# The SSM input regroup in `u_out`: moving the projected `u` block from channel-major to chunk-position-major layout by direct SBUF-to-SBUF DMAs

A Trainium2 kernel in Tile, reviewed for correctness before it was run.

## The reference

~~~python
import math
import jax, jax.numpy as jnp
from jax import lax
import numpy as np
D_MODEL = 1024
BATCH = 1
SEQ = 512
DEPTH = 2
N_MIXERS = 2
N_HEADS = 16
HEAD_DIM = D_MODEL // N_HEADS
Q_BLOCK = 128
SSM_GROUP = 16
N_GROUPS = D_MODEL // SSM_GROUP
STATE = 64
D_FF = ((8 * D_MODEL // 3 + 127) // 128) * 128
CONV_W = 3
N_ATTN = (DEPTH + 1) // 2
N_SSM = DEPTH // 2
EPS = 1e-6
DT_MIN = 1e-3
DT_MAX = 1e-1
kernel_name = "hybrid_stickbreak_s5_convffn_adaln"
def rms_norm(x, g):
    xf = x.astype(jnp.float32)
    y = xf * lax.rsqrt(jnp.mean(xf * xf, axis=-1, keepdims=True) + EPS)
    return (y * g.astype(jnp.float32)).astype(x.dtype)
def modulate(h, shift, scale):
    return h * (1 + scale[:, None, :]) + shift[:, None, :]
def stick_breaking_attention(h, w_qkv, w_o):
    b, s, d = h.shape
    q, k, v = jnp.split(h @ w_qkv, 3, axis=-1)
    to_heads = lambda t: t.reshape(b, s, N_HEADS, HEAD_DIM).transpose(0, 2, 1, 3)
    q, k, v = to_heads(q), to_heads(k), to_heads(v)
    kf = k.astype(jnp.float32)
    vf = v.astype(jnp.float32)
    n_blk = s // Q_BLOCK
    qb = q.reshape(b, N_HEADS, n_blk, Q_BLOCK, HEAD_DIM).transpose(2, 0, 1, 3, 4)
    key_pos = jnp.arange(s)
    scale = HEAD_DIM ** -0.5
    def block(args):
        q_blk, blk_idx = args
        q_pos = blk_idx * Q_BLOCK + jnp.arange(Q_BLOCK)
        z = jnp.einsum('bhqd,bhkd->bhqk', q_blk.astype(jnp.float32), kf) * scale
        mask = key_pos[None, :] < q_pos[:, None]
        log_beta = jax.nn.log_sigmoid(z)
        log_1mb = jnp.where(mask, jax.nn.log_sigmoid(-z), 0.0)
        suffix = lax.cumsum(log_1mb, axis=3, reverse=True) - log_1mb
        w = jnp.where(mask, jnp.exp(log_beta + suffix), 0.0)
        o = jnp.einsum('bhqk,bhkd->bhqd', w, vf)
        return o.astype(h.dtype)
    o = lax.map(block, (qb, jnp.arange(n_blk)))
    o = o.transpose(1, 0, 3, 2, 4).reshape(b, s, d)
    return o @ w_o
def s5_ssm(h, w_in, a_re, a_im, log_dt, b_re, b_im, c_re, c_im, d_skip, w_glu, b_glu, w_o):
    b, s, d = h.shape
    u = h @ w_in
    uf = u.astype(jnp.float32)
    ug = uf.reshape(b, s, N_GROUPS, SSM_GROUP)
    lam = lax.complex(a_re.astype(jnp.float32), a_im.astype(jnp.float32))
    dt = jnp.exp(log_dt.astype(jnp.float32))[:, None]
    lam_bar = jnp.exp(lam * dt)
    b_mat = lax.complex(b_re.astype(jnp.float32), b_im.astype(jnp.float32))
    b_bar = ((lam_bar - 1) / lam)[..., None] * b_mat
    bu = jnp.einsum('gph,bsgh->bsgp', b_bar, ug.astype(jnp.complex64))
    a_seq = jnp.broadcast_to(lam_bar, (1, s, N_GROUPS, STATE))
    def combine(e1, e2):
        a1, x1 = e1
        a2, x2 = e2
        return a2 * a1, a2 * x1 + x2
    _, states = lax.associative_scan(combine, (a_seq, bu), axis=1)
    c_mat = lax.complex(c_re.astype(jnp.float32), c_im.astype(jnp.float32))
    y = jnp.einsum('ghp,bsgp->bsgh', c_mat, states).real.reshape(b, s, d)
    y = (y + d_skip.astype(jnp.float32) * uf).astype(h.dtype)
    z = jax.nn.gelu(y)
    g = z * jax.nn.sigmoid(z @ w_glu + b_glu)
    return g @ w_o
def conv_ffn(h, w_up, conv_w, conv_b, w_down):
    up = h @ w_up
    up = lax.conv_general_dilated(
        up, conv_w[:, None, :], window_strides=(1,), padding=[(CONV_W - 1, 0)],
        dimension_numbers=('NWC', 'WIO', 'NWC'), feature_group_count=2 * D_FF) + conv_b
    gate, val = jnp.split(up, 2, axis=-1)
    return (jax.nn.silu(gate) * val) @ w_down
def setup_inputs(seed: int = 0) -> dict:
    key = jax.random.key(seed)
    ks = iter(jax.random.split(key, 40))
    nrm = lambda shape, std: jax.random.normal(next(ks), shape, jnp.float32) * std
    D, G, P, H, F = D_MODEL, N_GROUPS, STATE, SSM_GROUP, D_FF
    n_idx = jnp.arange(P, dtype=jnp.float32)
    inp = {}
    inp["x"] = nrm((BATCH, SEQ, D), 1.0)
    inp["c"] = nrm((BATCH, D), 1.0)
    inp["norm_mix"] = 1.0 + nrm((DEPTH, D), 0.02)
    inp["norm_ffn"] = 1.0 + nrm((DEPTH, D), 0.02)
    inp["w_mod"] = nrm((DEPTH, D, 6 * D), 0.5 * D ** -0.5)
    inp["b_mod"] = nrm((DEPTH, 6 * D), 0.02)
    inp["w_qkv"] = nrm((N_ATTN, D, 3 * D), D ** -0.5)
    inp["w_o_attn"] = nrm((N_ATTN, D, D), D ** -0.5)
    inp["w_in_ssm"] = nrm((N_SSM, D, D), D ** -0.5)
    inp["a_re"] = -0.5 + nrm((N_SSM, G, P), 0.01)
    inp["a_im"] = math.pi * n_idx + nrm((N_SSM, G, P), 0.01)
    inp["log_dt"] = jax.random.uniform(next(ks), (N_SSM, G), jnp.float32,
                                       math.log(DT_MIN), math.log(DT_MAX))
    inp["b_re"] = nrm((N_SSM, G, P, H), (2 * H) ** -0.5)
    inp["b_im"] = nrm((N_SSM, G, P, H), (2 * H) ** -0.5)
    inp["c_re"] = nrm((N_SSM, G, H, P), (2 * P) ** -0.5 * 4.0)
    inp["c_im"] = nrm((N_SSM, G, H, P), (2 * P) ** -0.5 * 4.0)
    inp["d_skip"] = nrm((N_SSM, D), 1.0)
    inp["w_glu"] = nrm((N_SSM, D, D), D ** -0.5)
    inp["b_glu"] = nrm((N_SSM, D), 0.02)
    inp["w_o_ssm"] = nrm((N_SSM, D, D), D ** -0.5)
    inp["w_up"] = nrm((DEPTH, D, 2 * F), D ** -0.5)
    inp["conv_w"] = nrm((DEPTH, CONV_W, 2 * F), CONV_W ** -0.5)
    inp["conv_b"] = nrm((DEPTH, 2 * F), 0.02)
    inp["w_down"] = nrm((DEPTH, F, D), F ** -0.5)
    inp["norm_out"] = 1.0 + nrm((D,), 0.02)
    inp["w_fin"] = nrm((D, 2 * D), 0.5 * D ** -0.5)
    inp["b_fin"] = nrm((2 * D,), 0.02)
    return inp
def reference(x, c, norm_mix, norm_ffn, w_mod, b_mod, w_qkv, w_o_attn, w_in_ssm,
              a_re, a_im, log_dt, b_re, b_im, c_re, c_im, d_skip, w_glu, b_glu, w_o_ssm,
              w_up, conv_w, conv_b, w_down, norm_out, w_fin, b_fin):
    c_act = jax.nn.silu(c)
    for i in range(DEPTH):
        mod = c_act @ w_mod[i] + b_mod[i]
        sh1, sc1, g1, sh2, sc2, g2 = jnp.split(mod, 6, axis=-1)
        h = modulate(rms_norm(x, norm_mix[i]), sh1, sc1)
        j = i // N_MIXERS
        if i % N_MIXERS == 0:
            y = stick_breaking_attention(h, w_qkv[j], w_o_attn[j])
        else:
            y = s5_ssm(h, w_in_ssm[j], a_re[j], a_im[j], log_dt[j], b_re[j], b_im[j],
                       c_re[j], c_im[j], d_skip[j], w_glu[j], b_glu[j], w_o_ssm[j])
        x = x + g1[:, None, :] * y
        h = modulate(rms_norm(x, norm_ffn[i]), sh2, sc2)
        x = x + g2[:, None, :] * conv_ffn(h, w_up[i], conv_w[i], conv_b[i], w_down[i])
    fin = c_act @ w_fin + b_fin
    sh, sc = jnp.split(fin, 2, axis=-1)
    return modulate(rms_norm(x, norm_out), sh, sc)
_drawn_inputs = setup_inputs
def setup_inputs(seed=0):
    import zlib
    import numpy as np
    out = dict(_drawn_inputs(seed))
    spreads = {}
    factors = {'norm_mix': 8.0,
     'norm_ffn': 7.087,
     'a_re': 64.0,
     'b_im': 2.688,
     'c_im': 2.677,
     'b_glu': 64.0,
     'conv_b': 7.45,
     'norm_out': 8.333,
     'b_re': 2.978,
     'c_re': 2.949,
     'b_fin': 2.902}
    for name, (base, spread) in spreads.items():
        noise = np.random.default_rng([zlib.crc32(name.encode()), seed]).standard_normal(out[name].shape)
        drawn = base * np.exp(spread * noise) if base else spread * noise
        out[name] = __import__('jax').numpy.asarray(drawn.astype(out[name].dtype))
    for name, factor in factors.items():
        out[name] = (out[name] * factor).astype(out[name].dtype)
    return out
~~~

## The kernel before

This version passed the check below.

Parts that the change does not touch are left out, as marked.

~~~python
import math
from contextlib import ExitStack, contextmanager
import concourse.bass as bass
import concourse.tile as tile
from concourse import mybir
F32 = mybir.dt.float32
F32R = mybir.dt.float32r
BF16 = mybir.dt.bfloat16
I32 = mybir.dt.int32
AF = mybir.ActivationFunctionType
ALU = mybir.AluOpType
PSUM = bass.MemoryType.PSUM
DRAM = bass.MemoryType.DRAM
P = 128
T = 512
D = 1024
KD = D // P
F = 2816
NF = F // P
NH = 16
HD = 64
NG = 64
NPAIR = NG // 2
GROUPS = (8, 8, 6)
CH = 8
NC = T // CH
EPS = 1e-6
NW = 5
MIDK = 1
STATK = 0
HEADK = 6
HEADS = (1, 2)
HEADB = (3, 2)
HEADW = (4, 8, 11, 13)
UPRE = 12
NACC = 6
NIDLE = (7, 4, 4)
USTG = (6, 7)
BGU = 2
PACE = 12.0
NHOLD = 2
APIN = 7
FILL = (4, 7, 10, 14)
FILL0 = (8, 10, 12, 14)
FILL7 = (6, 9, 12, 15)
TST = (0, 2, 3)
FINK = 5
FINV = 1
FINA = 8
FINS = 8
FINT = 1
FINL = 1
FORD = (0, 1, 2, 3, 4, 5, 6, 7)
FINC = 512
NGLU = 5
NU = 4
NPRE = 3
KPRE = 5
NWT = 4
MIDN = 2
TAIL = 3
DUP = 's'
QK = 'kq'
BGA = 5
ZM = ((1, 0), (1, 1), (3, 0), (3, 1))
OMB = 9
TAUX = 7
_COLS = [("c0", KD), ("norm_mix", 2 * KD), ("norm_ffn", 2 * KD), ("b_mod", 96), ("norm_out", KD),
         ("b_fin", 16), ("b_glu", KD), ("conv_w", 2 * 3 * 2 * NF), ("conv_b", 2 * 2 * NF),
         ("d_skip", KD), ("log_dt", NPAIR), ("a_re", NPAIR), ("a_im", NPAIR)]
_OFF = {}
# ... lines 72 to 75 left out
NSMALL = _n
NMOD = _OFF["conv_w"]
OUT_SHAPE = (2, D * T // 2)
# ... lines 79 to 81 left out
def _trunk(ctx, tc, I, out, tap):
    nc = tc.nc
    V, S, G, PE, SP = nc.vector, nc.scalar, nc.gpsimd, nc.tensor, nc.sync
    def pool(name, bufs=1, **kw):
        return ctx.enter_context(tc.tile_pool(name=name, bufs=bufs, **kw))
# ... lines 87 to 94 left out
    def bank(p=None, name="ps"):
        p = p or mm
        return p.tile([P, 512], F32, tag="b", name=name)
    x = [xp.tile([P, T], F32, tag=f"x{k}", name=f"x{k}") for k in range(KD)]
    small = cp.tile([P, NSMALL], F32, tag="small", name="small")
    consts = cp.tile([P, 272], F32, tag="consts", name="consts")
    gctx = ExitStack()
    gvp = gctx.enter_context(tc.tile_pool(name="gemv", bufs=1, side="right"))
    cact = gvp.tile([P, D], F32, tag="cact", name="cact")
    crow = wp.tile([P, D], F32, tag="wraw", bufs=3, name="crow")[0:1, :]
    SP.dma_start(crow, I["c"])
    for k in range(KD):
        SP.dma_start(x[k], I["xT"][k * P:(k + 1) * P, :])
    ident = consts[:, 0:128]
    maskf = consts[:, 128:256]
    delta = consts[:, 256:272]
    ones = cp.tile([P, P], F32, tag="ones", name="ones")
    V.memset(ones, 1.0)
    epst = cp.tile([P, 1], F32, tag="epst", name="epst")
    V.memset(epst, EPS)
    maskb = cp.tile([P, T], BF16, tag="maskb", name="maskb")
    def sm(name, i=0, n=KD):
        o = _OFF[name] + i
        return small[:, o:o + n]
    pin = {"head": []}
    line = {}
    def follow(eng, fn):
# ... lines 122 to 124 left out
    def load_w(src, n=D, name="w", own=None, lined=False):
        raw = wp.tile([P, D], F32, tag="wraw", bufs=3, name=name + "_r")
        if isinstance(own, list):
            pin["load"] = SP.dma_start(raw, src)
            cols = slice(0, D // 2), slice(D // 2, D)
            for q, cs in enumerate(cols):
# ... lines 131 to 134 left out
        if own:
            wh, wl = (own.tile([P, D], F32R, tag=name + g, name=name + g) for g in ("_h", "_l"))
        else:
            wh = wp.tile([P, D], F32R, tag="wH", bufs=NW, name=name + "_h")
            wl = wp.tile([P, D], F32R, tag="wL", bufs=NW, name=name + "_l")
        pin["load"] = SP.dma_start(raw[:, :n], src)
        order = follow if lined else lambda eng, fn: fn()
        order("S", lambda: S.activation(wh[:, :n], raw[:, :n], AF.Copy))
        pin["split"] = order("V", lambda: V.tensor_tensor(wl[:, :n], raw[:, :n], wh[:, :n].bitcast(F32), ALU.subtract))
        return wh, wl
    def mm3(ps, lhs, rhs, start, stop, pinned=False):
# ... lines 146 to 151 left out
    def head_w(srcs, nm):
        hx = ExitStack()
        own = hx.enter_context(tc.tile_pool(name=f"hw{nm}", bufs=1, side="right", reuse_waits="tile"))
# ... lines 155 to 159 left out
    raw = cp.tile([P, 112], F32, tag="modraw", name="modraw")
    mod = cp.tile([P, 112], F32, tag="mod", name="mod")
    G.memset(raw, 0.0)
    def gemv_step(col, pinned=True, w=None, load=True, lined=False):
        if w is None:
            w = gvp.tile([P, D], F32, tag="wg", bufs=2, name=f"wg{col}")
        if load:
            SP.dma_start(w, I["w_modT"][col * P:(col + 1) * P, :])
        mul = lambda: V.scalar_tensor_tensor(w, w, 1.0, cact, ALU.mult, ALU.mult, accum_out=raw[:, col:col + 1])
        ins = follow("V", mul) if lined else mul()
# ... lines 170 to 191 left out
    def scale_of(name, l, base):
        a = cp.tile([P, KD], F32, tag=f"A{name}{l}", name=f"A{name}{l}")
        V.scalar_tensor_tensor(a, mod[:, base:base + KD], 1.0, sm(name, l * KD), ALU.add, ALU.mult)
        return a
    HALF = (slice(0, T // 2), slice(T // 2, T))
    FULL = slice(0, T)
    def new_acc():
        return np_.tile([P, T], F32, tag="acc", bufs=1, name="acc")
    def acc_sq(acc, k, cr=FULL):
        if k == 0:
            S.activation(acc[:, cr], x[0][:, cr], AF.Square)
        else:
            sq = np_.tile([P, T], F32, tag="sq", bufs=2, name="sq")
            S.activation(sq[:, cr], x[k][:, cr], AF.Square)
            V.tensor_tensor(acc[:, cr], acc[:, cr], sq[:, cr], ALU.add)
    def rstd_new(acc):
        return dict(acc=acc, ps=bank(aux, "stat"), dg=np_.tile([P, T], F32, tag="dg", bufs=1, name="dg"), bc={})
    def pe_pin(ins):
        tc.keep_in_program_order(ins)
    def sqrt_table():
        warm = np_.tile([P, 64], F32, tag="warm", bufs=1, name="warm")[:, 0:1]
        tc.keep_in_program_order(S.activation(warm, ones[:, 0:1], AF.Sqrt))
    def rstd_y(R, cr, pinned=False, more=(), between=lambda: None):
# ... lines 215 to 224 left out
        v, sd, y, t = (np_.tile([P, 4], F32, tag=g, bufs=2, name=g)[:, :t1 - t0] for g in ("nv", "nsd", "ny", "ntm"))
# ... lines 226 to 245 left out
    def new_h():
        hh = [hp_.tile([P, T], F32R, tag=f"hH{k}", name=f"hH{k}") for k in range(KD)]
        hl = [hp_.tile([P, T], F32R, tag=f"hL{k}", name=f"hL{k}") for k in range(KD)]
        return hh, hl
    def half_cols(ap, cr):
        return ap.rearrange("p (j c) -> p j c", j=CH)[:, :, cr.start // CH:cr.stop // CH]
    def norm_tile(h, k, bc, a, b, cr=FULL, pinned=False, first=None, mid=None):
        n = cr.stop - cr.start
        t = np_.tile([P, T], F32, tag="nt1", bufs=2, name="nt1")[:, :n]
        u = np_.tile([P, T], F32, tag="nt2", bufs=1, name="nt2")[:, :n]
        for part in HALF if cr == FULL and isinstance(bc, dict) else (cr,):
            src = bc[part.start] if isinstance(bc, dict) else bc
            pin["nt"] = V.tensor_tensor(t[:, part.start - cr.start:part.stop - cr.start], x[k][:, part], src[:, part], ALU.mult)
        hh, hl = h[0][k][:, cr], h[1][k][:, cr]
        hf = hh.bitcast(F32)
        keep = pe_pin if pinned else lambda ins: None
        keep(pin["nt"])
        if first:
            first()
# ... lines 265 to 271 left out
        keep(dve)
        pin["head"].append([act, aff, dve])
    def head_mm(R, h, a, b, hd):
        pin["head"] = []
        todo = [(k, HALF[0]) for k in range(HEADK)] + [(k, HALF[1]) for k in range(HEADK)] + [(k, FULL) for k in range(HEADK, KD)]
        made = 0
# ... lines 278 to 288 left out
    def behind_head(pins=None):
        with ExitStack() as st:
            for ins in pin["head"][-1] if pins is None else pins:
                st.enter_context(tc.issue_after(ins.ins))
            yield
    def resid(mt, ps, gate, cr, acc2, perm, lined=False):
        xs, pv = x[mt][:, cr], ps[:, cr]
        if perm:
            xs = xs.rearrange("p (c j) -> p j c", j=CH)
            pv = half_cols(ps, cr)
        add = lambda: V.scalar_tensor_tensor(xs, pv, gate, xs, ALU.mult, ALU.add)
# ... lines 300 to 302 left out
    def out_proj(wsrc, rhs, gcol, acc2, nm, tail=TAIL, perm=False, n=D, after=lambda: None, part=(), last=None, head=None, getw=None, step=lambda: None, early={}):
# ... lines 304 to 335 left out
        if head:
            pin["hw"] = head_w(*head)
        sqrt_table()
        R = rstd_new(acc2)
# ... lines 340 to 359 left out
    def ffn(l, R, prep=None, last=None, hook=lambda: None):
# ... lines 361 to 364 left out
        with ExitStack() as fc:
            fp = fc.enter_context(tc.tile_pool(name=f"ffn{l}", bufs=1, reuse_waits="tile"))
# ... lines 367 to 381 left out
            def conv(i, s, ps):
                mt = s * NF + i
                ca = fp.tile([P, T], F32, tag=f"ca{s}", bufs=2, name=f"ca{s}")
# ... lines 385 to 391 left out
            def unit_out(i, j, pss, nxt=lambda: None):
# ... lines 393 to 396 left out
                m = fp.tile([P, T], F32, tag="gm", bufs=1, name="gm")
                follow("V", lambda: V.tensor_tensor(m, cg, cv, ALU.mult))
                nxt()
                gh = fp.tile([P, T], F32R, tag=f"gH{j}", name=f"gH{i}")
                gl = fp.tile([P, T], F32R, tag=f"gL{j}", name=f"gL{i}")
# ... lines 402 to 413 left out
            for gi, gn in enumerate(GROUPS):
# ... lines 415 to 418 left out
                if gi == 0:
                    hx, ws = pin["hw"]
                    hd = [(q, s, ws[2 * q + s], bank(name=f"up{l}_{q}_{s}")) for q in range(2) for s in range(2)]
                    head_mm(R, h, a, b, [q[2:] for q in hd])
                    hx.close()
                    for q in range(4):
                        with behind_head(pin["head"][HEADW[q]]):
                            split_next(False)
                    pin["prep"] = [pin["split"]]
                    for q in range(2):
                        gs.append(unit_out(q, q, [hd[2 * q + s][3] for s in range(2)]))
# ... lines 430 to 458 left out
    def attention(acc, late):
        with ExitStack() as av_, ExitStack() as ac:
            vp = av_.enter_context(tc.tile_pool(name="attnv", bufs=1, reuse_waits="tile"))
            otile = lambda i, nm: vp.tile([P, T], F32, tag=f"o{i}", name=nm)
            wgs = vp.tile([P, 4, D], F32, tag="vn", name="wgs")
            def wload(v, k):
                c = mcol(0, v, k)
                pe_pin(SP.dma_start(wgs[:, (2 * k + 1 - v) % 4, :], I["w_modT"][c * P:(c + 1) * P, :]))
            wload(1, 0)
            SP.dma_start(consts, I["consts"])
            SP.dma_start(small[:, :NMOD], I["small"][:, :NMOD])
            wload(0, 0)
            a = cp.tile([P, KD], F32, tag="Amix0", name="Amix0")
            def loads(k):
                for v in (1, 0):
                    wload(v, k)
                raw = wp.tile([P, D], F32, tag="wraw", bufs=3, name=f"wv{k}_r")
                pin["load"] = SP.dma_start(raw, I["w_v"][k * P:(k + 1) * P, :])
                pe_pin(pin["load"])
                return raw
            def high(k):
                w = [wp.tile([P, D], F32R, tag=f"w{g.upper()}", bufs=NW, name=f"wv{k}_{g}") for g in "hl"]
# ... lines 481 to 496 left out
            R = rstd_new(acc)
            R["bc"] = {0: bank(aux, "rbc"), T // 2: bank(name="rbc")}
            rb = np_.tile([P, T], F32, tag="sq", bufs=2, name="rb")
# ... lines 500 to 512 left out
            raw0 = wp.tile([P, D], F32, tag="wraw", bufs=3, name="wv0_r")
            pe_pin(SP.dma_start(raw0, I["w_v"][0:P, :]))
            wv0 = [wp.tile([P, D], F32R, tag=f"w{g.upper()}", bufs=NW, name=f"wv0_{g}") for g in "hl"]
            def high0(q):
# ... lines 517 to 530 left out
            raws = {1: loads(1)}
            SP.dma_start(small[:, NMOD:], I["small"][:, NMOD:])
            raws[2] = loads(2)
            for q, cr in enumerate(HALF):
# ... lines 535 to 540 left out
            for k in range(1, KD):
# ... lines 542 to 553 left out
                w = nxt[0]
            last_load = pin["load"]
            G.memset(maskb[:, :T - P], 0.0)
            G.tensor_scalar(maskb[:, T - P:], maskf, -1.0, 1.0, ALU.mult, ALU.add)
            vn = vp.tile([P, 4, D], F32, tag="vn", name="vn")
# ... lines 559 to 566 left out
            warm = np_.tile([P, 64], F32, tag="warm", bufs=1, name="warm")[:, 0:1]
            pe_pin(S.activation(warm, ones[:, 0:1], AF.Sigmoid))
            ap = ac.enter_context(tc.tile_pool(name="attn", bufs=1, reuse_waits="tile"))
            kz = [[ap.tile([P, T], F32R, tag=f"kz{b}{h2}", name=f"kz{b}{h2}") for h2 in range(2)] for b in range(2)]
# ... lines 571 to 573 left out
            with behind_head([last_load]):
                SP.dma_start(sV[0:1, :].rearrange("o (a b) -> (o a) b", a=16), kz[0][0][HD:HD + 16, :D // 16].bitcast(F32))
            vs = [otile(i, f"vs{i}") for i in range(8)]
            for i in range(8):
                nb, tt = divmod(i, 4)
                SP.dma_start(sV[1 + tt * P:1 + (tt + 1) * P, nb * 512:(nb + 1) * 512], vn[:, tt, nb * 512:(nb + 1) * 512])
            for i in range(8):
                nb, tt = divmod(i, 4)
                SP.dma_start(vs[i], sV[tt * P:(tt + 1) * P, nb * 512:(nb + 1) * 512])
            for i in range(8):
                nb, tt = divmod(i, 4)
# ... lines 585 to 590 left out
            def proj(pr):
                units, r = [], [None, None]
                qk[pr] = r
                def unit(s, w, ps, k):
# ... lines 595 to 598 left out
                    if s:
                        kl = kz[pr % 2]
                        st = [ap.tile([P, T], F32R, tag=g, bufs=2, name=f"{g}{pr}") for g in ("kA", "kB")]
                    else:
                        st = [np_.tile([P, T], F32, tag=g, bufs=2, name=f"q_{g}{pr}").bitcast(F32R) for g in ("sq", "nt1")]
                    for h2, (t, own, other) in enumerate(((st[0], lo, hi), (st[1], hi, lo))):
                        S.activation(t[own], ps[own], AF.Copy)
                        if s:
                            if DUP == "d":
                                SP.dma_start(t[other], t[own])
                            elif DUP == "s":
                                S.activation(t[other], ps[own], AF.Copy)
# ... lines 611 to 622 left out
            def z_row(pr, i):
# ... lines 624 to 635 left out
                for h2 in range(2):
                    om = ap.tile([P, T], F32, tag="om", bufs=OMB, name="om")
                    S.activation(om[:, :n], zs[h2][:, :n], AF.Sigmoid, scale=-scale)
                    pin["scan"] = V.tensor_tensor_scan(om[:, :n][:, ::-1], om[:, :n][:, ::-1], maskb[:, T - n:][:, ::-1], 1.0, ALU.mult, ALU.max)
                    wts[pr][h2][i] = om
            wT = {}
            def t_grp(pr, gi):
                js = ((0,), (1,), (2, 3))[gi]
                for h2 in range(2):
# ... lines 645 to 652 left out
                    t = ap.tile([P, T], F32, tag="wT", bufs=NWT, name="wT")
# ... lines 654 to 724 left out
            window(7, wo_units(range(KPRE), range(3)), FILL7)
            with behind_head([pin["scan"]]):
                bg(4, False)
            early = {mt: load_w(wsrc(mt), name=f"wo{mt}") for mt in (3, 4)}
# ... lines 729 to 733 left out
            R = out_proj(wsrc, list(zip(oh, ol)), mcol(0, 2, 0), acc2, "wo", part=[(w, ps, 7) for w, ps in part], early=early,
                         head=([up_src(0, q, s) for q in range(2) for s in range(2)], "upo"))
        return R
    sB = dram.tile([8, P, 2, 512], F32, tag="sB", name="sB")
    sC = dram.tile([8, P, 8, P], F32, tag="sC", name="sC")
    sT = dram.tile([8, P, 8, P], F32, tag="sT", name="sT")
    sR = dram.tile([8, P, 2, 256], F32, tag="sR", name="sR")
    sL = dram.tile([2, 8, NPAIR * P], F32, tag="sL", name="sL")
    decay = cp.tile([P, NPAIR], F32, tag="decay", name="decay")
    def ssm_prep(fc):
        pp = fc.enter_context(tc.tile_pool(name="prep", bufs=1, reuse_waits="tile"))
        E = G
# ... lines 746 to 754 left out
        def gen():
            pw = pp.tile([P, 2, 9, NPAIR], F32, tag="pw", name="pw")
            npi = pp.tile([P, 9, NPAIR], F32, tag="npi", name="npi")
            fr, fi = (pp.tile([P, NPAIR], F32, tag=g, name=g) for g in ("fr", "fi"))
            tc1 = ExitStack()
            pt_ = tc1.enter_context(tc.tile_pool(name="prept", bufs=1, reuse_waits="tile"))
            def v32(tag, n=NPAIR, dt=F32):
                return pt_.tile([P, n], dt, tag=tag, name=tag)
            def expo(dst, src):
                xx, k, r, p = (v32(f"e{q}") for q in range(4))
                ki = v32("eki", dt=I32)
                MAGIC = 12582912.0
# ... lines 767 to 785 left out
            NA = 9
            an, k, co, si = (pt_.tile([P, NA, NPAIR], F32, tag=g, name=g) for g in ("an", "sk", "co", "si"))
            for q in range(NA):
                V.tensor_scalar(an[:, q, :], ph, float(1 << q), None, ALU.mult)
            MAGIC = 12582912.0
# ... lines 791 to 807 left out
            tmp, tmp2 = (pt_.tile([P, 3, NPAIR], F32, tag=g, name=g) for g in ("c1", "c2"))
# ... lines 809 to 828 left out
            lf = pt_.tile([P, 2, 8, NPAIR], F32, tag="lf", name="lf")
            lt1, lt2 = (pt_.tile([P, 8, NPAIR], F32, tag=g, name=g) for g in ("lt1", "lt2"))
# ... lines 831 to 833 left out
            def lf_out():
# ... lines 835 to 837 left out
                lt = pt_.tile([P, 4, P], F32, tag="lt", name="lt")
                S.activation(lt.rearrange("p m n -> p (m n)"), pt, AF.Copy)
                SP.dma_start(sL.rearrange("r (s a) (q n) -> (a q) (r s) n", s=2, n=P), lt)
            HP = NPAIR // 2
            for hb in range(2):
                ps_ = slice(hb * HP, (hb + 1) * HP)
                tb = pt_.tile([P, 2, HP, NC], F32, tag="tb", name="tb")
                tt = pt_.tile([P, 2, HP, 32], F32, tag="tt", name="tt")
# ... lines 846 to 859 left out
            pb = tc2.enter_context(tc.tile_pool(name="prepb", bufs=1, reuse_waits="tile"))
            kza = pb.tile([P, 2, 112 + P], F32, tag="kz", name="kz")
            bda = pb.tile([P, 2, 2, 4, 32], F32, tag="bd", name="bd")
            E.memset(kza[:, :, :112], 0.0)
            E.memset(bda, 0.0)
            t1 = pb.tile([P, 4 * 144], F32, tag="t1", name="t1")
            t2 = pb.tile([P, 4 * 144], F32, tag="t2", name="t2")
            bb = pb.tile([P, 2, NPAIR, 16], F32, tag="bb", name="bb")
            ball = pb.tile([P, 2, NPAIR, 16], F32, tag="bl", name="ball")
            for ri in range(2):
                SP.dma_start(ball[:, ri].rearrange("p a b -> p (a b)"), I[("b_re", "b_im")[ri]])
            def v3(t):
                return t[:, :512].rearrange("p (q o) -> p q o", o=16)
            cmul(bb[:, 0], bb[:, 1], ball[:, 0], ball[:, 1], bcast(fr, 16), bcast(fi, 16), v3(t1), v3(t2))
            def direct(bi, bd, cl):
# ... lines 875 to 881 left out
                for j in range(8):
                    SP.dma_start(sT[bi].rearrange("(h j) g c -> j g h c", j=8)[j], kz[:, 112 - 16 * j:240 - 16 * j])
            def held(out, in_):
                tc.keep_in_program_order(SP.dma_start(out, in_))
            def load_bl(bi):
                lam = pb.tile([P, 2, 512], F32, tag="lam", name="lam")
                bt = pb.tile([P, 2, 512], F32, tag="bt", name="bt")
# ... lines 889 to 893 left out
            def cl_out(bi, cl):
                for ri in range(2):
                    for g2 in range(2):
                        held(sC[bi, ri * 64:ri * 64 + 64].rearrange("n (q g) c -> g n q c", g=2)[g2],
                             cl[g2 * 64:g2 * 64 + 64, ri, :, 1:, :].rearrange("n q a h -> n q (a h)"))
            owe = None
            nxt = load_bl(0)
            for bi in range(8):
                qs = slice(bi * 4, bi * 4 + 4)
                if owe:
                    cl_out(bi - 1, owe[2])
                bc = pb.tile([P, 2, 4, 16], F32, tag="bc", name="bc")
                for ri in range(2):
                    held(bc[:, ri].rearrange("p a b -> p (a b)"), I[("c_re", "c_im")[ri]][:, bi * 64:(bi + 1) * 64])
                bl = pb.tile([P, 2, 512], F32, tag="bl", name="bl")
                lam, bt = nxt
                cmul(bl[:, 0], bl[:, 1], lam[:, 0], lam[:, 1], bt[:, 0], bt[:, 1], t1[:, :512], t2[:, :512])
                yield
                held(sB[bi].rearrange("p r n -> p (r n)"), bl.rearrange("p r n -> p (r n)"))
                if bi < 7:
                    nxt = load_bl(bi + 1)
                if owe:
                    direct(*owe)
                cl = pb.tile([P, 2, 4, 9, 16], F32, tag="cl", name="cl")
                def v4(t):
                    return t[:, :4 * 144].rearrange("p (q a h) -> p q a h", q=4, a=9)
                def cpv(ap):
                    v = ap[:, :, qs].rearrange("p a q -> p q a")
                    return v.rearrange("p q (a o) -> p q a o", o=1).to_broadcast([P, 4, 9, 16])
                def cv(ri):
                    return bc[:, ri].rearrange("p q (o h) -> p q o h", o=1).to_broadcast([P, 4, 9, 16])
                E.tensor_tensor(v4(t1), cv(0), cpv(pw[:, 0]), ALU.mult)
                E.tensor_tensor(v4(t2), cv(1), cpv(npi), ALU.mult)
                E.tensor_tensor(cl[:, 0], v4(t1), v4(t2), ALU.add)
                E.tensor_tensor(v4(t1), cv(0), cpv(npi), ALU.mult)
                E.tensor_tensor(v4(t2), cv(1), cpv(pw[:, 0]), ALU.mult)
                E.tensor_tensor(cl[:, 1], v4(t1), v4(t2), ALU.subtract)
                bd = bda[:, bi % 2]
                for g2 in range(2):
                    rr = slice(g2 * 64, g2 * 64 + 64)
                    E.tensor_copy(bd[rr, :, :, g2 * 16:g2 * 16 + 16], bb[rr, :, qs, :])
                owe = bi, bd, cl
                yield
            cl_out(7, owe[2])
            direct(*owe)
            tc2.close()
        g = gen()
        def step():
            try:
                with behind_head(), behind_head(pin["prep"]):
                    next(g)
                return True
            except StopIteration:
                return False
        return step
    sU = dram.tile([8, CH, P, NC], F32, tag="sU", name="sU")
    sV = dram.tile([T + 1, D], F32, tag="sV", name="sV")
    def ssm(R):
        b = mod[:, mcol(1, 0, 0):mcol(1, 0, 0) + KD]
        a = scale_of("norm_mix", 1, mcol(1, 1, 0))
        h = new_h()
        with ExitStack() as zc:
            zp = zc.enter_context(tc.tile_pool(name="ssz", bufs=1, reuse_waits="tile"))
            zf = [zp.tile([P, T], F32, tag=f"z{k}", name=f"z{k}") for k in range(KD)]
            blk = [dict() for _ in range(8)]
            with ExitStack() as sc:
                tp = sc.enter_context(tc.tile_pool(name="sst", bufs=1, reuse_waits="tile"))
                def load_scan(bi):
                    d = blk[bi]
                    d["B"] = tp.tile([P, 2, 512], F32, tag="pB", bufs=2, name="pB")
                    d["R"] = tp.tile([P, 2, 256], F32, tag="pR", bufs=2, name="pR")
                    for g, src in (("B", sB), ("R", sR)):
                        follow("P", lambda: SP.dma_start(d[g].rearrange("p r n -> p (r n)"), src[bi].rearrange("p r n -> p (r n)")))
                def load_out(bi):
                    d = blk[bi]
                    d["T"] = tp.tile([P, 8, P], F32, tag="pT", bufs=2, name="pT")
                    d["C"] = tp.tile([P, 8, P], F32, tag="pC", bufs=2, name="pC")
                    for g, src in (("T", sT), ("C", sC)):
                        follow("P", lambda: SP.dma_start(d[g].rearrange("p r n -> p (r n)"), src[bi].rearrange("p r n -> p (r n)")))
                for bi in range(2):
                    load_scan(bi)
                for bi in range(2):
                    load_out(bi)
                hx, ws = pin["hw"]
                hd = [(ws[bi], bank(name=f"u{bi}")) for bi in range(4)]
                head_mm(R, h, a, b, hd)
                hx.close()
                sp = sc.enter_context(tc.tile_pool(name="ssm", bufs=1, reuse_waits="tile"))
                dense = []
                def run(n):
                    for q in range(min(n, len(dense))):
                        dense.pop(0)()
                def mm(*q, **kw):
                    pe_pin(PE.matmul(*q, **kw))
                def u_out(bi, ps):
                    d = blk[bi]
                    ut = sp.tile([P, CH, NC], F32, tag="ut", bufs=2, name="ut")
                    S.activation(ut, ps.rearrange("p (c j) -> p j c", j=CH), AF.Copy)
                    S.dma_start(sU[bi].rearrange("j p c -> p j c"), ut)
                    u = d["u"] = sp.tile([P, 8, NC], F32, tag="u", bufs=NU, name="u")
                    pin["u"] = SP.dma_start(u.rearrange("p g c -> p (g c)"), sU[bi].rearrange("j (h g) c -> h j (g c)", g=8))
                for bi in range(4):
                    u_out(bi, hd[bi][1])
                u_loads = pin["u"]
                bg(2)
                rhos = [sp.tile([P, 4, NC], F32, tag=f"rho{q}", name=f"rho{q}") for q in range(2)]
                sts = [sp.tile([P, 8, NC], F32, tag=f"st{q}", name=f"st{q}") for q in range(2)]
                for q in range(2):
                    V.memset(rhos[q][:, :, 0:1], 0.0)
                    V.memset(sts[q][:, :, 0:1], 0.0)
                def st_scan(bi):
                    d = blk[bi]
                    u = d["u"]
                    rho = rhos[bi % 2]
                    S.activation(rho[:, :, 1:], decay[:, bi * 4:bi * 4 + 4].rearrange("p (q o) -> p q o", o=1).to_broadcast([P, 4, NC - 1]), AF.Copy)
                    pv = bank(aux, name=f"pv{bi}")
                    for q in range(4):
                        for ri in range(2):
                            for g2 in range(2):
                                mm(pv[g2 * 64:g2 * 64 + 64, ri * 256 + q * 64:ri * 256 + q * 64 + 64],
                                   d["B"][:, ri, q * P + g2 * 64:q * P + g2 * 64 + 64], u[:, 2 * q + g2, :], start=True, stop=True)
                    R = d["R"]
                    v2 = pv.rearrange("p (r n) -> p r n", r=2)
                    cosb, sinb = (R[:, q:q + 1, :].to_broadcast([P, 2, 256]) for q in range(2))
                    rho = rho.rearrange("p q c -> p (q c)")
                    def tmp(tag, bufs=1):
                        return sp.tile([P, 2, 256], F32, tag=tag, bufs=bufs, name=tag)
                    m1, m2, vr = tmp("m1", 2), tmp("m2"), tmp("vr")
                    V.tensor_tensor(m1, v2, cosb, ALU.mult)
                    V.tensor_tensor(m2, v2[:, ::-1, :], sinb, ALU.mult)
                    for ri in range(2):
                        V.tensor_tensor(m1[:, ri], m1[:, ri], m2[:, ri], (ALU.add, ALU.subtract)[ri])
                        V.tensor_tensor_scan(vr[:, ri], rho, m1[:, ri], 0.0, ALU.mult, ALU.add)
                    s1, s2 = tmp("m1", 2), tmp("m2")
                    V.tensor_tensor(s1, vr, cosb, ALU.mult)
                    V.tensor_tensor(s2, vr[:, ::-1, :], sinb, ALU.mult)
                    for ri in range(2):
                        pin["comb"] = V.tensor_tensor(s1[:, ri], s1[:, ri], s2[:, ri], (ALU.subtract, ALU.add)[ri])
                    st = d["st"] = sts[bi % 2]
                    for ri in range(2):
                        for g2 in range(2):
                            S.activation(st[ri * 64:ri * 64 + 64].rearrange("p (q g) c -> p q g c", g=2)[:, :, g2, 1:],
                                         s1[g2 * 64:g2 * 64 + 64, ri].rearrange("p (q c) -> p q c", q=4)[:, :, :NC - 1], AF.Copy)
                def st_out(bi):
                    d = blk[bi]
                    u, st = d["u"], d["st"]
                    py = bank(aux, name=f"py{bi}")
                    for src, tab in ((u, "T"), (st, "C")):
                        for q in range(4):
                            for g2 in range(2):
                                mm(py[g2 * 64:g2 * 64 + 64, q * P:(q + 1) * P], src[:, 2 * q + g2, :], d[tab][:, 2 * q + g2, :],
                                   start=tab == "T" and q == 0, stop=tab == "C" and q == 3)
                    yn = d["yn"] = sp.tile([P, 8, 4, 16], F32, tag="yn", bufs=2, name="yn")
                    S.activation(yn.rearrange("p i q h -> p q i h"), py.rearrange("p (q i h) -> p q i h", q=4, i=8), AF.Copy)
                def st_tr(bi):
                    yn = blk[bi]["yn"]
                    for i in range(4):
                        pe_pin(PE.transpose(pz[:, i * P:(i + 1) * P], yn[:, 2 * i:2 * i + 2].rearrange("p i q h -> p (i q h)"), ident))
                    for i in range(2):
                        for g2 in range(2):
                            S.activation(zf[bi][g2 * 64:g2 * 64 + 64].rearrange("p (a i c) -> p a i c", a=4, i=2)[:, :, i, :],
                                         pz[i * 64:i * 64 + 64].rearrange("p (a g c) -> p a g c", a=4, g=2)[:, :, g2, :], AF.Gelu_apprx_tanh)
                    tap(f"z{bi}", zf[bi])
                def u_units(bi):
                    with behind_head(pin["head"][HEADW[bi - 4]]):
                        w = load_w(I["w_in"][bi * P:(bi + 1) * P, :], name=f"win{bi}")
                    ps = bank(name=f"u{bi}")
                    def unit(k):
                        mm3(ps, wk(w, k), (h[0][k], h[1][k]), k == 0, k == KD - 1, True)
                        if k == KD - 1:
                            u_out(bi, ps)
                    dense.extend(lambda k=k: unit(k) for k in range(KD))
                def glu_units(k):
                    with behind_head([u_loads]):
                        w = load_w(I["w_gluk"][k * P:(k + 1) * P, :], n=NGLU * P, name=f"wglk{k}")
                    S.activation(zh[0][k], zf[k], AF.Copy)
                    V.tensor_tensor(zh[1][k], zf[k], zh[0][k].bitcast(F32), ALU.subtract)
                    dense.extend(lambda mt=mt: mm3(gb[mt], wk(w, mt), (zh[0][k], zh[1][k]), k == 0, k == KD - 1, True) for mt in range(NGLU))
                def glu_w(mt):
                    return load_w(I["w_glu"][(mt - NGLU) * P:(mt - NGLU + 1) * P, :], name=f"wgl{mt}")
                u_units(4)
                u_units(5)
                run(UPRE)
                st_scan(0)
                load_scan(2)
                u_units(6)
                run(USTG[0])
                st_scan(1)
                u_units(7)
                run(USTG[1])
                pz = bank(name="pz")
                gb = None
                for s_ in range(2, 10):
                    st_out(s_ - 2)
                    if s_ < 8:
                        st_scan(s_)
                    if s_ + 1 < 8:
                        load_scan(s_ + 1)
                    if s_ < 8:
# ... lines 1093 to 1100 left out
                    if s_ >= 8:
                        with behind_head([pin["comb"]]):
                            bg(4, False)
                    run(100)
# ... lines 1105 to 1111 left out
            gp = zc.enter_context(tc.tile_pool(name="ssg", bufs=1, reuse_waits="tile"))
            gz = []
            for mt in range(KD):
# ... lines 1115 to 1121 left out
                sg = gp.tile([P, T], F32, tag="sg", bufs=2, name="sgl")
                S.activation(sg, ps, AF.Sigmoid, bias=sm("b_glu", mt, 1))
                V.tensor_tensor(sg, sg, zf[mt], ALU.mult)
                gh = gp.tile([P, T], F32R, tag=f"gzH{mt}", name=f"gzH{mt}")
                gl = gp.tile([P, T], F32R, tag=f"gzL{mt}", name=f"gzL{mt}")
# ... lines 1127 to 1132 left out
            R = out_proj(lambda mt: I["w_os"][mt * P:(mt + 1) * P, :], gz, mcol(1, 2, 0), acc2, "wos", perm=True, after=lambda: bg(min(1, sum(q[0] is not None for q in bgq) - 24)),
# ... lines 1134 to 1142 left out
    for k in range(KD):
        sq = acc if k == 0 else np_.tile([P, T], F32, tag=("sq", "nt1")[k % 2], bufs=2, name="sq")
# ... lines 1145 to 1153 left out
    R = attention(acc, late)
    for k in range(KD):
        tap(f"x1_{k}", x[k])
    R = ffn(0, R, prep=ssm_prep)
    for k in range(KD):
        tap(f"x2_{k}", x[k])
    R = ssm(R)
# ... lines 1161 to 1163 left out
    H = T // 2
    out_t = out[0].rearrange("(d t) -> d t", t=H)
    out_n = out[1].rearrange("(t d) -> t d", d=D)
    with ExitStack() as fctx:
        F_ = {}
        def hook():
            bg(1000)
            gctx.close()
            op = F_["op"] = fctx.enter_context(tc.tile_pool(name="fin", bufs=1, side="right", reuse_waits="tile"))
            F_["a"] = scale_of("norm_out", 0, mcol(2, 1, 0))
            sF = dram.tile([D], F32, tag="sF", name="sF")
            SP.dma_start(sF.rearrange("(k p) -> p k", p=P), b)
            F_["brow"] = op.tile([P, D], F32, tag="brow", name="brow")
            SP.dma_start(F_["brow"], sF.rearrange("(o d) -> o d", o=1).to_broadcast([P, D]))
        ca, cb = HALF
        def last(R):
            op, a, brow = F_["op"], F_["a"], F_["brow"]
            bcs = op.tile([P, H], F32, tag="bcs", name="bcs")
            bci = S.activation(bcs, R["bc"][0][:, ca], AF.Copy)
            sq = op.tile([P, T], F32, tag="sq", name="sq7")
            sqi = V.tensor_tensor(sq[:, cb], x[KD - 1][:, cb], x[KD - 1][:, cb], ALU.mult)
            xa = [op.tile([P, H], F32, tag=f"xa{k}", name=f"xa{k}") for k in range(KD)]
# ... lines 1186 to 1195 left out
            o2 = [op.tile([P, 2, H], F32, tag=f"o2{q}", name="fo") for q in range(4)]
            for q, k in enumerate(FORD):
                t = op.tile([P, H], F32, tag="t", bufs=4, name="ft")
# ... lines 1199 to 1207 left out
                if FORD.index(k ^ 1) < q:
                    SP.dma_start(out_t[(k & 6) * P:((k & 6) + 2) * P, :].rearrange("(k p) t -> p k t", p=P), o2[k // 2])
            n = D // FINC
            for q in [(1, n - 1)] + [(tt, c) for tt in range(2) for c in range(n) if (tt, c) != (1, n - 1)]:
# ... lines 1212 to 1214 left out
                o = op.tile([P, FINC], F32, tag="on", bufs=2 * n, name="fn")
# ... lines 1216 to 1218 left out
                else:
                    V.scalar_tensor_tensor(o, src, y[:, tt:tt + 1], brow[:, cs], ALU.mult, ALU.add)
                SP.dma_start(out_n[tt * P:(tt + 1) * P, cs], o)
        ffn(1, R, last=last, hook=hook)
def _layout(i):
# ... lines 1224 to 1285 left out
def kernel(**inputs):
# ... lines 1287 to 1290 left out
    aps = {k: nc.dram_tensor(f"in_{k}_dram", arrays[f"in_{k}_dram"].shape, F32, kind="ExternalInput").ap()
           for k in (n[3:-5] for n in arrays)}
    out = nc.dram_tensor("out_0_dram", OUT_SHAPE, F32, kind="ExternalOutput").ap()
# ... lines 1294 to 1298 left out
~~~

## The change

Each projected block of the S5 layer must be regrouped so that the partition axis carries the pair of chunk position and in-group channel, with groups and chunks along the free axis. The earlier version staged this through the DRAM buffer `sU`, with one store and one dependent load. This version drops the round trip: for each of the eight chunk positions `j`, one DMA on the scalar queue copies `ut[:, j, :]` straight into a 16-partition band of `u`. That removes a DRAM write-then-read latency from the critical path ahead of the scan.

~~~diff
--- before.py
+++ after.py
@@ -988,11 +988,11 @@
                 def u_out(bi, ps):
                     d = blk[bi]
                     ut = sp.tile([P, CH, NC], F32, tag="ut", bufs=2, name="ut")
                     S.activation(ut, ps.rearrange("p (c j) -> p j c", j=CH), AF.Copy)
-                    S.dma_start(sU[bi].rearrange("j p c -> p j c"), ut)
                     u = d["u"] = sp.tile([P, 8, NC], F32, tag="u", bufs=NU, name="u")
-                    pin["u"] = SP.dma_start(u.rearrange("p g c -> p (g c)"), sU[bi].rearrange("j (h g) c -> h j (g c)", g=8))
+                    for j in range(CH):
+                        pin["u"] = S.dma_start(u[j * 16:(j + 1) * 16], ut[:, j, :])
                 for bi in range(4):
                     u_out(bi, hd[bi][1])
                 u_loads = pin["u"]
                 bg(2)
~~~

## The check

The check is the build for the chip, then a run in the instruction-level simulator with its race detector on. The run must end, and the outputs must be finite and agree with the reference within bounds. The ways it can end:

A. it passes
B. a data race: two accesses to the same memory (SBUF, PSUM or DRAM) that nothing orders, a PSUM bank conflict among them
C. a semaphore race: a wait that different increments can meet, or an increment or clear that is not ordered with a wait and can change what the wait sees
D. deadlock or hang: instructions wait on each other for ever, whether the build finds the cycle, the simulator stops, or the run times out
E. NaN or inf turns up in an output or on the way
F. wrong values: finite, but they differ from the reference by more than the check allows
G. a read of memory that was never written or still holds another tile's data, or an access out of bounds
H. the build refuses the kernel: no space, an operand or instruction that the hardware rules do not allow, or a check of the builder such as low-precision accumulation
I. the chip stops the program with an error

## The review, before the run

**Layout of `u` (least trusted place).** `ut` holds channel `p` on partitions and `(j, c)` along the row. The removed load read `sU[bi].rearrange("j (h g) c -> h j (g c)", g=8)`. Channel `p` is therefore `h*8 + g`, with 16 values of `h`. The source streams in order `h, j, (g c)` into `u` viewed as `p (g c)`, so the old layout is `u[h*8 + j, g, c] = ut[h*8 + g, j, c]`.

The new line is `S.dma_start(u[j * 16:(j + 1) * 16], ut[:, j, :])`. The destination streams as `(16, 8, 64)` and the source as `(128, 64)`. Source partition `h*8 + g` lands at band row `h`, free index `g`. The new layout is `u[j*16 + h, g, c] = ut[h*8 + g, j, c]`. The free axis is unchanged, but the partition axis has gone from `(h j)` to `(j h)`.

**Consumers of that partition order.** `st_out` contracts `u[:, 2 * q + g2, :]` against `d["T"][:, 2 * q + g2, :]` over partitions. `T` is loaded unchanged from `sT`, and `sT` is written as `sT[bi].rearrange("(h j) g c -> j g h c", j=8)[j]`. Row `r` of `T` is therefore `h = r // 8`, `j = r % 8`.

Row `r` of the new `u` is `j = r // 16`, `h = r % 16`. The two agree only where `16j + h = 8h + j`, that is `15j = 7h`, which gives rows 0 and 105. The other 126 of 128 rows meet the wrong coefficient. As an example, `u` row 1 is `(j=0, h=1)` while `T` row 1 is `(j=1, h=0)`.

`st_scan` contracts the same `u` with `d["B"]`. The `load_bl` body is left out, but the unchanged `B` table had to match the old `u`, so it also expects `(h j)`. No visible line in the diff reorders `sB`, `sT`, `bt` or `lam`. `_layout` permutes channels in DRAM and could only repair this if it had changed too, which it has not.

**Size of the error.** Both the local convolution through `T` and the carried state through `B` are scrambled, and causality within a chunk is lost. The result goes through Gelu, the GLU, `w_os` and the gate into the residual `x`. A rough estimate from the input scales is a change of about a tenth of `x`. A kernel that splits its weight projections into high and low parts is presumably held far tighter than that. Nothing overflows: the scrambled sums have the same scale, and the decays are unchanged.

**Ordering.** The DMAs read `ut` after the `S.activation` that writes it, and Tile tracks that dependency. The eight writes cover disjoint bands 0–15 up to 112–127, so all of `u` is written. Reuse of `ut` (2 slots) and `u` (`NU` = 4) waits on all accessors, including all eight DMAs. Matmuls on `u` wait for each DMA. Removing `sU` also removes the DRAM read-after-write.

**`pin["u"]`.** It is now an ACT-queue DMA. `behind_head([u_loads])` in `glu_units` therefore orders the ACT work of `load_w` instead of the SP load. This is a scheduling order only, with no wait. The `wraw` slots are still first written in code order, and SP has fewer waits than before, so no cycle appears.

**DMA legality.** Unequal shapes with equal counts were already accepted: `[128,512]` against `[16,8,512]` in the removed load, and `[8,16,128]` against `[128,128]` for `sT`. Counts here are 16·8·64 = 128·64 = 8192. Dtypes match, so a scalar-queue DMA needs no cast. The Trainium skill's "DMA: Bandwidth & Descriptors" page warns about SBUF patterns that step partitions in a later dimension. Neither operand is written that way, though a builder that splits the 128-partition source would be a small risk. Descriptor counts are far below the limit.

**Unused `sU`.** It is still declared but never accessed, so it is harmless.

**PSUM.** Bank use is unchanged.

Chances: A 4%, B 2%, C 1%, D 2%, E 1%, F 82%, G 2%, H 5%, I 1%.

Forecast: F

## The result

The version gave wrong values.

~~~text
output 0 (1, 512, 1024): relative error 1.397e-01 (under 2e-2 is asked for); farthest at (0, 0, 419): 2.4648869037628174 for 24.394987106323242
~~~

## The repair

A later version passed the same check. Against the failing version:

~~~diff
--- before.py
+++ after.py
@@ -985,19 +985,19 @@
                         dense.pop(0)()
                 def mm(*q, **kw):
                     pe_pin(PE.matmul(*q, **kw))
                 def u_out(bi, ps):
                     d = blk[bi]
                     ut = sp.tile([P, CH, NC], F32, tag="ut", bufs=2, name="ut")
                     S.activation(ut, ps.rearrange("p (c j) -> p j c", j=CH), AF.Copy)
                     u = d["u"] = sp.tile([P, 8, NC], F32, tag="u", bufs=NU, name="u")
                     for j in range(CH):
-                        pin["u"] = S.dma_start(u[j * 16:(j + 1) * 16], ut[:, j, :])
+                        pin["u"] = S.dma_start(u[j:P:CH], ut[:, j, :])
                 for bi in range(4):
                     u_out(bi, hd[bi][1])
                 u_loads = pin["u"]
                 bg(2)
                 rhos = [sp.tile([P, 4, NC], F32, tag=f"rho{q}", name=f"rho{q}") for q in range(2)]
                 sts = [sp.tile([P, 8, NC], F32, tag=f"st{q}", name=f"st{q}") for q in range(2)]
                 for q in range(2):
                     V.memset(rhos[q][:, :, 0:1], 0.0)
                     V.memset(sts[q][:, :, 0:1], 0.0)
~~~

## Why

**The fault.** The change replaces a store and a load through `sU` with eight direct copies, and in doing so it permutes the partitions of `u`. The removed load read `sU[bi].rearrange("j (h g) c -> h j (g c)", g=8)` into `u`. Channel `p = h*8 + g` at chunk position `j` therefore went to partition `h*8 + j`, free index `(g, c)`.

The new line is `S.dma_start(u[j * 16:(j + 1) * 16], ut[:, j, :])`. The source streams as 128 rows of 64 and the destination as 16 rows of 8·64. Source row `h*8 + g` lands at row `h` of the band, free index `g`. The partition is now `j*16 + h`. The free axis is right, but the partition axis has become `(j h)` instead of `(h j)`.

**Why that gives wrong values.** The tables still have the old order. `sT` is written through `sT[bi].rearrange("(h j) g c -> j g h c", j=8)[j]`, so row `r` of `T` belongs to `j = r % 8`, `h = r // 8`. Row `r` of the new `u` holds `j = r // 16`, `h = r % 16`. They agree when `16j + h = 8h + j`, that is `15j = 7h`: only at rows 0 and 127. The other 126 rows of each contraction of `u` over partitions multiply an input by another input's coefficient.

**The reported element.** The error is worst at position 0, where `i = 0` and `c = 0`. The carried state adds nothing there, since `V.memset(sts[q][:, :, 0:1], 0.0)` clears column 0, so within this layer the `T` product alone can be at fault. The window `112 - 16 * j:240 - 16 * j` over zeroed leading columns makes `T` zero at `i = 0` for every `j > 0`. Only rows 0, 8, …, 120 count. In the faulty `u` these rows hold positions 0, 0, 1, 1, …, 7, 7, so 14 of the 16 inputs come from later positions of the chunk. The state path through `B` is scrambled too and affects later chunks.

All sums stay finite and of ordinary size. The damage passes through the GELU, GLU and output projection into the residual, and the check reports a relative error of 1.397e-01 against a bound of 2e-2.

**The repair.** One line changes: the destination becomes `u[j:P:CH]`, which is partitions `j, j + 8, …, j + 120`, 16 of them. Band row `h` is now partition `h*8 + j`, the order the tables expect. The eight destinations are still disjoint and still cover all 128 partitions. This cures the fault; nothing about the check or its tolerance is touched.

The rest of the change stays and passes the check in the simulator: the direct SBUF-to-SBUF copies, the scalar queue, the removed trip through `sU`, and `pin["u"]` naming the last of the eight DMAs. That run also shows that `B`, whose loader `load_bl` is mostly left out, expects the same order.

**Not settled.** How the error divides between the `T` and `B` paths was not run separately. No timing is shown for the direct copies.

## On a chip

Wrong numbers are to be expected on a chip too, because the copies as written name the wrong partitions. Whether they would be the same numbers is not shown. Both operands lie in SBUF, the source over 128 partitions and the destination over 16, and the Trainium skill's page "DMA: Bandwidth & Descriptors" says that an SBUF-side pattern whose later dimension steps whole partitions builds and runs but mis-addresses. If the builder splits the 128 source rows into 16 by 8 to match the destination, this version and the repair both meet that rule. Neither the lowered pattern nor a chip run is shown.

## The review in hindsight

The forecast was right and named the cause. The deciding step was to write both layouts as formulas, "`u[h*8 + j, g, c] = ut[h*8 + g, j, c]`" against "`u[j*16 + h, g, c] = ut[h*8 + g, j, c]`", and then to compare the new one with the unchanged writer of `sT` instead of judging the copies alone. It also held that `B` must share the old order although its loader is left out, which the repaired run bears out.

There is one slip in the arithmetic. The review says the two orders agree at "rows 0 and 105". The second solution of `15j = 7h` is `j = 7, h = 15`, and its row is `16*7 + 15 = 127`; 105 is the value of `15j`, not the row. The count of 126 mismatched rows is still right.

The guess of "about a tenth of `x`" was marked as rough and agrees in size with the reported 1.397e-01. The review could have gone further and worked out position 0, where the zero state column leaves only the `T` path.

## What to carry to other kernels

When a copy through a staging buffer is replaced by direct copies, write the old and the new placement as index formulas and compare them axis by axis, since equal element counts and full coverage do not show a permutation. Then find each operand that is contracted with the moved tensor over partitions, and check that its writer uses the same order. `(h j)` and `(j h)` have the same size, so neither the build nor a race detector objects; here only the comparison with the reference did. Where both sides of a copy lie in SBUF and span different numbers of partitions, check also that the pattern the builder emits steps partitions in its first dimension alone.
